# A change to a kernel

A Trainium2 kernel in Tile. Each change is traced through the code before it is run; then its result is given, and at the end why.

## The inputs

From the reference program:

~~~python
D_MODEL = 1024
BATCH = 1
SEQ = 256
DEPTH = 1
HEAD_DIM = 64
Q_BLOCK = 128
A_HEADS = 4
IDX_HEADS = 4
IDX_DIM = 32
DSA_TOPK = 256
B_HEADS = 4
N_NSA_KV = 6
CMP_BLOCK = 32
CMP_STRIDE = 16
CMP_HIDDEN = 256
SLC_BLOCK = 64
SLC_TOPN = 16
WINDOW = 512
FORCE_SCORE = 1e9
C_HEADS = 4
C_VDIM = 2 * HEAD_DIM
N_BUCKETS = 32
MAX_DISTANCE = 128
N_BIAS_HEADS = A_HEADS + B_HEADS + C_HEADS
N_EXPERTS = 32
TOP_K = 4
D_FF = D_MODEL
SWIGLU_LIMIT = 7.0
SWIGLU_ALPHA = 1.702
DN_ALPHA = (2 * DEPTH) ** 0.25
DN_BETA = (8 * DEPTH) ** -0.25
LN_EPS = 1e-5
A_W = A_HEADS * HEAD_DIM
B_W = B_HEADS * HEAD_DIM
C_W = C_HEADS * C_VDIM
IN_SIZES = (A_HEADS * HEAD_DIM, HEAD_DIM, HEAD_DIM,
            IDX_HEADS * IDX_DIM, IDX_DIM, IDX_HEADS,
            B_HEADS * HEAD_DIM, N_NSA_KV * HEAD_DIM, 3 * B_HEADS,
            C_HEADS * 2 * HEAD_DIM, C_HEADS * 2 * HEAD_DIM, C_W,
            3 * D_MODEL)
D_IN = sum(IN_SIZES)
kernel_name = "hybrid_dsa_nsa_diff_moe_deepnorm_adaln"
def setup_inputs(seed: int = 0) -> dict:
    key = jax.random.key(seed)
    ks = jax.random.split(key, 32)
    L, D = DEPTH, D_MODEL
    cmp_in = CMP_BLOCK * HEAD_DIM
    return {
        "x": _normal(ks[0], (BATCH, SEQ, D), 1.0),
        "c": _normal(ks[1], (BATCH, D), 1.0),
        "rel_bias": _normal(ks[2], (N_BUCKETS, N_BIAS_HEADS), 0.5),
        "mod_attn_w": _normal(ks[3], (L, D, 3 * D), 0.1 * D ** -0.5),
        "mod_attn_b": _normal(ks[4], (L, 3 * D), 0.02),
        "w_in": _normal(ks[5], (L, D, D_IN), D ** -0.5),
        "cmp_pos": _normal(ks[6], (L, 2, CMP_BLOCK, HEAD_DIM), 0.1),
        "cmp_w1": _normal(ks[7], (L, 2, cmp_in, CMP_HIDDEN), cmp_in ** -0.5),
        "cmp_w2": _normal(ks[8], (L, 2, CMP_HIDDEN, HEAD_DIM), CMP_HIDDEN ** -0.5),
        "diff_lambda": _normal(ks[9], (L, 4, HEAD_DIM), 0.1),
        "diff_norm_g": 1.0 + _normal(ks[10], (L, C_VDIM), 0.02),
        "w_branch_a": _normal(ks[11], (L, A_W, D), A_W ** -0.5),
        "w_branch_b": _normal(ks[12], (L, B_W, D), B_W ** -0.5),
        "w_branch_c": _normal(ks[13], (L, C_W, D), C_W ** -0.5),
        "w_out": _normal(ks[14], (L, D, D), DN_BETA * D ** -0.5),
        "ln1_g": 1.0 + _normal(ks[15], (L, D), 0.02),
        "ln1_b": _normal(ks[16], (L, D), 0.02),
        "mod_ffn_w": _normal(ks[17], (L, D, 3 * D), 0.1 * D ** -0.5),
        "mod_ffn_b": _normal(ks[18], (L, 3 * D), 0.02),
        "router_w": _normal(ks[19], (L, D, N_EXPERTS), D ** -0.5),
        "router_b": _normal(ks[20], (L, N_EXPERTS), 0.01),
        "exp_w_gu": _normal(ks[21], (L, N_EXPERTS, D, 2 * D_FF), D ** -0.5),
        "exp_b_gu": _normal(ks[22], (L, N_EXPERTS, 2 * D_FF), 0.02),
        "exp_w_down": _normal(ks[23], (L, N_EXPERTS, D_FF, D), DN_BETA * D_FF ** -0.5),
        "exp_b_down": _normal(ks[24], (L, N_EXPERTS, D), 0.02),
        "ln2_g": 1.0 + _normal(ks[25], (L, D), 0.02),
        "ln2_b": _normal(ks[26], (L, D), 0.02),
    }
def setup_inputs(seed=0):
    import zlib
    import numpy as np
    out = dict(_drawn_inputs(seed))
    spreads = {}
    factors = {'cmp_pos': 3.288,
     'diff_lambda': 5.356,
     'diff_norm_g': 6.158,
     'router_b': 4.155,
     'exp_b_gu': 8.0,
     'exp_b_down': 6.38,
     'ln2_g': 2.801,
     'ln2_b': 2.803}
    for name, (base, spread) in spreads.items():
        noise = np.random.default_rng([zlib.crc32(name.encode()), seed]).standard_normal(out[name].shape)
        drawn = base * np.exp(spread * noise) if base else spread * noise
        out[name] = __import__('jax').numpy.asarray(drawn.astype(out[name].dtype))
    for name, factor in factors.items():
        out[name] = (out[name] * factor).astype(out[name].dtype)
    return out
~~~

## The kernel

This version passes the check below. Parts that the changes do not touch are left out, as marked.

~~~python
import math
from contextlib import ExitStack
import numpy as np
import concourse.bass as bass
import concourse.tile as tile
from concourse import mybir
F32 = mybir.dt.float32
F32R = mybir.dt.float32r
I32 = mybir.dt.int32
AF = mybir.ActivationFunctionType
OP = mybir.AluOpType
AX = mybir.AxisListType
S = 256
D = 1024
NE = 32
LAM_INIT = 0.2
ALPHA = 2.0 ** 0.25
EPS = 1e-5
NEG = -1e30
TAKEN = -3e38
# ... lines 21 to 27 stand in the diff
def _constants():
    p = np.arange(128)[:, None]
    j = np.arange(128)[None, :]
    parts = [
        ("ident", (p == j)),
        ("upper", (p < j)),
        ("ones", np.ones((128, 128))),
        ("fold16", (p % 16 == np.arange(16)[None, :])),
        ("iota", np.where(j < CAP, j - BIG, 0.0) + 0 * p),
        ("diag", np.where(j <= p, 0.0, NEG)),
        ("cmp0", np.where(16 * np.arange(32)[None, :] + 31 <= p, 0.0, NEG)),
        ("cmp1", np.where((16 * np.arange(32)[None, :] + 31 <= p + 128) & (np.arange(32)[None, :] < 15), 0.0, NEG)),
        ("iota32", np.arange(32)[None, :] + 0 * p),
        ("key", 31 - np.arange(32)[None, :] + np.maximum(FIXED - np.arange(32)[None, :], 0) * 1e6 + 0 * p),
        ("swap", (j == (p + 64) % 128)),
        ("id32", (p % 32 == np.arange(32)[None, :])),
        ("row", p),
    ]
    first = ("upper", "fold16", "diag", "cmp0", "cmp1", "swap")
    groups = []
    for early in (False, True):
        at, arrays = 0, []
        for name, a in parts:
            if (name in first) == early:
                a = np.asarray(a, np.float32)
                CONSTS[name] = (early, at, a.shape[1])
                at += a.shape[1]
                arrays.append(a)
        groups.append(np.ascontiguousarray(np.concatenate(arrays, 1)))
    return groups
def _buckets():
    v = np.arange(384)
    d = 255 - v
    n = np.maximum(d, 0)
    nf = np.maximum(n, 1).astype(np.float32)
    large = 16 + (np.log(nf / np.float32(16)) / np.float32(math.log(8.0)) * np.float32(16)).astype(np.int32)
    b = np.where(n < 16, n, np.minimum(large, 31))
    one = np.zeros((33, 384), np.float32)
    one[b[d >= 0], v[d >= 0]] = 1.0
    one[32, d < 0] = NEG
    return one
class Stream:
    def __init__(self, nc, pool, ahead):
        self.nc, self.pool, self.ahead = nc, pool, ahead
        self.todo, self.loads, self.highs, self.lows, self.units, self.parts, self.at = [], 0, 0, 0, {}, {}, {}
        self.others, self.turn = [], 0
        self.small = None
    def half(self, kind):
        return self.small.tile([128, 1024], F32R, tag=kind, name=kind, bufs=PARTS)
    def place(self):
        return self.big.tile([128, 2048], F32, tag="place", name="raw", bufs=PARTS)
    def keep(self):
        many = len(self.others)
        at = next(j for j in ((self.turn + i) % many for i in range(many)) if self.others[j] == self.place)
        self.others = self.others[:at] + self.others[at + 1:]
        self.turn = (self.turn - (at < self.turn)) % len(self.others)
        return self.place()
    def buffer(self):
        if self.others:
            get = self.others[self.turn]
            self.turn = (self.turn + 1) % len(self.others)
            return get()
        return self.raw()
    def raw(self):
        return self.pool.tile([128, 2048], F32, tag="raw", name="raw", bufs=RAW)
    def unit(self, ap, m=None):
        n = ap.shape[-1]
        m = m or n // 2
        t = self.buffer()
        self.nc.sync.dma_start(out=t[:, :n], in_=ap)
        return t[:, :m], t[:, m:n]
    def add(self, key, get, n=2048, whole=False):
        self.at[key] = len(self.todo)
        self.todo.append((key, get, n, whole))
    def load(self, last):
        while self.loads <= min(last, len(self.todo) - 1):
            self.units[self.loads] = self.unit(self.todo[self.loads][1]())
            self.loads += 1
    def high(self, last):
        while self.highs <= min(last, 2 * len(self.todo) - 1):
            u, s = divmod(self.highs, 2)
            key, get, n, whole = self.todo[u]
            self.load(u)
            m = n // 2
            src = self.units[u][s]
            part = self.parts[self.highs] = [src, None, None, m]
# ... lines 114 to 118 left out
    def low(self, last):
        while self.lows <= min(last, self.highs - 1):
            part = self.parts[self.lows]
            src, hi, _, m = part
# ... lines 123 to 127 left out
    def ensure(self, half):
        while self.lows <= min(half, 2 * len(self.todo) - 1):
            self.high(self.lows)
            self.low(self.lows)
    def use(self, key, s):
        h = 2 * self.at[key] + s
# ... lines 134 to 138 left out
        src, hi, lo, m = self.parts.pop(h)
        return lambda a, w: (hi[:, a:a + w], lo[:, a:a + w])
def body(tc, A, taps=None):
# ... lines 142 to 144 left out
    with ctx:
        wp = ctx.enter_context(tc.tile_pool(name="w", bufs=1))
# ... lines 147 to 150 left out
        W = Stream(nc, wp, 3)
# ... lines 152 to 163 left out
        def add_units(key, unit, slots):
            for v in ((0, 4, 1, 5, 2, 6, 3, 7, 8, 10, 9, 11) if slots == 32 else range(12)):
                W.add((key, v), lambda v=v: unit(v), whole=True)
        def of(n, get):
            return n * [get]
        FIRST = (of(3, lambda: p8("raw", (128, 2048))) + of(2, lambda: s8((128, 2048), "raw"))
                 + of(RAW, W.raw) + of(PARTS, W.place)
# ... lines 171 to 183 left out
        g2d = dp.tile([1, D], F32, name="g2d")
        q = ctx.enter_context(tc.tile_pool(name="p1", bufs=1))
        parts = ExitStack()
        W.small = parts.enter_context(tc.tile_pool(name="parts", bufs=1))
        with ExitStack():
            def p8(name, shape=(128, 2, D)):
                return q.tile(list(shape), F32, tag="p8", name=name, bufs=4)
            def s4(name):
                return q.tile([128, D], F32, tag="s4", name=name, bufs=1)
            def s2(name, shape=(128, 512), dt=F32):
                return q.tile(list(shape), dt, tag="s2", name=name, bufs=11)
            def s1(name, shape):
                return q.tile(list(shape), F32, tag="s1", name=name, bufs=4)
# ... lines 197 to 207 left out
            moda = {0: W.unit(A["moda"][0])}
            nc.sync.dma_start(out=xT[:, 0:2], in_=A["xT"][:, 0:2])
            wg1 = {0: W.unit(A["wg1"][0], 896)}
# ... lines 211 to 216 left out
            dl = s1("dl", (128, 256))
            gC = sm("gC", (128, 128))
            rw = s1("rw", (128, 8, 32))
# ... lines 220 to 243 left out
            g1 = [ps() for _ in range(7)]
            g1w = {}
            def g1_prepare(k):
                r = moda.pop(k) if k in moda else W.unit(A["moda"][k])
                w = wg1.pop(k) if k in wg1 else W.unit(A["wg1"][k], 896)
# ... lines 249 to 257 left out
                ht = s1("ht", (128, S))
# ... lines 259 to 267 left out
                )):
                    hi, lo = W.half("hi"), W.half("lo")
# ... lines 270 to 278 left out
            def g1_multiply(k):
                for half in range(2):
                    hi, lo = g1w.pop((k, half))
# ... lines 282 to 309 left out
            W.add("u0", lambda: A["wu0"], 1664)
            SEQ = (("c", 0), ("cmp", 0), ("c", 1), ("cmp", 1), ("cmp", 2), ("c", 2), ("cmp", 3), ("c", 3))
            for name, u in SEQ:
                if name == "c":
                    W.add(("c", u), lambda u=u: A["wck"][u] if u < 2 else A["wcv"][u - 2])
                else:
                    W.add(("cmp", u), lambda u=u: A["cw1"][u // 2, u % 2])
            for u in range(12):
                W.add(("mg", u), lambda u=u: A["wmg"][u])
            for name, u in (("br", 0), ("br", 1), ("out", 0), ("br", 2), ("out", 1), ("br", 3), ("out", 2), ("out", 3)):
                W.add((name, u), lambda name=name, u=u: A["w" + name][u])
            W.ensure(2)
# ... lines 322 to 325 left out
            kvt = s1("kvt", (128, S))
# ... lines 327 to 343 left out
            for s in range(2):
                w = W.use("u0", s)
# ... lines 346 to 375 left out
            for h in range(4):
# ... lines 377 to 382 left out
                isc.append(t)
# ... lines 384 to 393 left out
            def take(rounds):
                for _ in range(rounds):
# ... lines 396 to 400 left out
            for j in range(2):
                blk, bs = s1("blk", (128, 16, 16)), s2("bs", (128, 16, 2, 16), F32R)
# ... lines 403 to 410 left out
                blks.append(bs)
            hb = ps()
            def compress(u):
                j, kh = divmod(u, 2)
                for s in range(2):
                    w = W.use(("cmp", u), s)
# ... lines 417 to 426 left out
            def keys(u):
                for s in range(2):
                    w = W.use(("c", u), s)
# ... lines 430 to 438 left out
            def values(u):
                if u == 0:
                    bb.extend([ps(), ps()])
                for s in range(2):
                    w = W.use(("c", 2 + u), s)
# ... lines 444 to 459 left out
            def compressed_0():
                chp.append(ps())
# ... lines 462 to 466 left out
            hidv = s1("hidv", (128, 2, 4, 32))
            POOL.memset(hidv, 0.0)
            vc = s1("vc", (128, 2, 128))
            POOL.memset(vc, 0.0)
            Pc = s1("Pc", (128, 2, 4, 32))
# ... lines 472 to 475 left out
            PcT = s1("PcT", (128, S))
# ... lines 477 to 538 left out
            def gate_half(u, s):
                w = W.use(("mg", u), s)
# ... lines 541 to 548 left out
            def gate_out(u):
                t = tgx[:, u] if u < 4 else s2("tg")
                ACT.activation(t, gbank.pop(u), AF.Tanh, scale=0.5)
                tg[u // 3, u % 3] = t
            R = {}
            def mod_row(r0, bias_row, done):
                state = {}
                def begin():
                    state["a"] = s4("acc")
                    POOL.memset(state["a"], 0.0)
                    POOL.dma_start(out=state["a"][0:1], in_=A["rows"][bias_row:bias_row + 1])
                def half(n):
                    if n % 2 == 0:
                        state["w"] = W.unit(A["modg"][r0 + n // 2])
# ... lines 563 to 565 left out
                def total():
# ... lines 567 to 570 left out
                return begin, half, total
# ... lines 572 to 579 left out
            def mod_column(n):
                k, s = divmod(n, 2)
                if s == 0:
                    state["w"] = W.unit(A["modf"][k])
# ... lines 584 to 587 left out
            for a, (begin, half, total) in enumerate(rows):
# ... lines 589 to 591 left out
                columns[2].append(total)
                rowtasks += halves_of + columns
            def row_task():
                for f in rowtasks.pop(0) if rowtasks else []:
# ... lines 596 to 600 left out
            class Map:
                def __init__(self, qb, base, kt, bt):
                    self.qb, self.base, self.kt, self.bt = qb, base, kt, bt
                def scores(self):
                    self.b = ps()
                    rows = slice(self.base, self.base + 64)
                    for i, a in SIDES:
                        mm(self.b[:, a], qT[rows, self.qb, i * 128:(i + 1) * 128], self.kt[rows, 0:128 * (i + 1)],
                           True, True, tile_position=(self.base, 0))
# ... lines 610 to 631 left out
            class PairMap(Map):
                def __init__(self, qb, e, kt, bt, v, o, first, last, gate, k):
                    super().__init__(qb, 64 * e, kt, bt)
                    self.e, self.v, self.o, self.first, self.last, self.gate, self.k = e, v, o, first, last, gate, k
# ... lines 636 to 639 left out
                def product(self):
                    if self.first:
# ... lines 642 to 644 left out
                    mm(o[:, 0:256], vpad[:, 0, a], self.PT[:, 0:256], self.first, False)
# ... lines 646 to 690 left out
            for pr in range(2):
                o = {}
                for n, (v, e) in enumerate(((1, 0), (1, 1), (2, 0), (2, 1))):
                    maps.append(PairMap(2 + pr, e, kT[:, v], plain(1, 2 * pr + e), v, o, n == 0, n == 3,
                                        bg[:, :, 2 * pr + e, v], 2 + pr))
            for pr in range(2):
                o = {}
                for e in range(2):
                    maps.append(PairMap(pr, e, kT[:, 0], chosen(2 * pr + e), 0, o, e == 0, e == 1, None, pr))
# ... lines 700 to 702 left out
            before.setdefault(1, []).append(compressed_3)
            before.setdefault(3, []).append(compressed_4)
            before.setdefault(4, []).append(compressed_5)
            before.setdefault(5, []).append(compressed_6)
            for h in range(4):
                before.setdefault(6 + h, []).append(lambda h=h: combine(h))
            before.setdefault(9, []).append(lambda: bias.__setitem__(2, bias_tile(2)))
# ... lines 710 to 712 left out
            def step_of(step):
                nonlocal pending
                for f in before.get(step, []):
# ... lines 716 to 719 left out
                def ensure():
                    if halves:
                        W.ensure(2 * W.at["mg", halves[0][0]] + halves[0][1] + W.ahead)
# ... lines 723 to 740 left out
                def gate():
                    nonlocal pending
                    if halves:
                        u, s = halves.pop(0)
# ... lines 745 to 747 left out
                def rows():
                    for _ in range(1 + (step % 3 == 0)):
# ... lines 750 to 762 left out
            for p in range(FIXED):
                add_units(p, lambda u, p=p: A["wexp"][p, u], 64)
            yb, mt = {}, {}
            def branch_half(dq, s):
                if s == 0:
                    yb[dq] = [ps(), ps(), ps()]
                w = W.use(("br", dq), s)
# ... lines 770 to 777 left out
            def rest(n):
                for _ in range(n):
                    row_task()
            def warm(n):
                z = ps()
                for _ in range(n):
                    mm(z[:, 0:128], C("ident"), C("ident"), True, True)
            with tc.manual_schedule(engines={mybir.EngineType.DVE, mybir.EngineType.Activation}):
# ... lines 786 to 807 left out
                rest(len(rowtasks))
# ... lines 809 to 828 left out
            def outs(dq, parts):
                mh, ml = mt[dq]
                if dq not in ow:
                    ow[dq] = [W.use(("out", dq), s) for s in range(2)]
# ... lines 833 to 839 left out
            rest(2)
# ... lines 841 to 843 left out
            rest(2)
# ... lines 845 to 847 left out
            rest(len(rowtasks))
            outs(2, [(0, 0), (0, 1), (1, 0)])
            merge(3)
            xr = s8([128, 2, D], "xr")
# ... lines 852 to 856 left out
            W.others = FIRST
            W.load(W.at[0, 0] + 4 + RAW)
# ... lines 859 to 864 left out
            x1 = s8([128, 2, D], "x1")
# ... lines 866 to 874 left out
            def spread(i):
                V.tensor_scalar(mv[i][:, 0:1], st[i][:, 0:1], st[i][:, 1:2], -1.0 / D, op0=OP.add, op1=OP.mult)
                ACT.activation(xr[:, i], x1[:, i], AF.Square, bias=mv[i][:, 0:1], accum_out=mv[i][:, 1:2])
                ACT.activation(rs[i][:, 0:1], mv[i][:, 1:2], AF.Sqrt, bias=eps[:], scale=1.0 / D)
# ... lines 879 to 909 left out
            W.big = ctx.enter_context(tc.tile_pool(name="places", bufs=1, reuse_waits="tile"))
            W.load(W.at[0, 0] + len(FIRST) - 3)
# ... lines 912 to 962 left out
        W.load(W.at[0, 0] + len(FIRST) - 1)
        W.others, W.turn = ROUND, 0
        def t2k(name, dt=F32):
            return s2(name, (128, 512), dt)
        def choose(sel, src, p, slots, past, engine=POOL):
            for i in range(2):
                out = sel[:, i].rearrange("p (r j) -> p r j", j=slots)
                iota = C("iota")[:, None, 0:slots].to_broadcast([128, 128 // slots, slots])
                if past:
                    engine.tensor_scalar(out, iota, src[:, i, p:p + 1], -float(past), op0=OP.subtract, op1=OP.is_equal)
                else:
                    engine.tensor_scalar(out, iota, src[:, i, p:p + 1], None, op0=OP.is_equal)
        first, side, last, turn = {}, {}, {}, {}
        def at(table, t, f):
            table.setdefault(t, []).append(f)
        def run(table, t):
            for f in table.pop(t, []):
                f()
        class Group:
            def __init__(self, src, members, past=0):
                self.src, self.members, self.past = src, members, past
                self.width = sum(n for p, n in members)
            def x(self, s, k):
                a = sum(n for p, n in self.members[:s])
                return self.X[k // 2][:, k % 2, a:a + self.members[s][1]]
            def choose(self, engine=POOL):
                self.X = [s15("X", (128, 2, 192)) for _ in range(4)]
                self.sel = s2("sel", (128, 2, 256))
                self.selT = [s1("selT", (128, 256)) for _ in self.members]
                self.wsl = q.tile([128, 2], F32, tag="wsl", name="wsl", bufs=2)
                for s, (p, n) in enumerate(self.members):
                    choose(self.sel[:, :, 128 * s:128 * s + 128], self.src, p, n, self.past, engine)
            def gather(self, t, c2):
                b = ps()
                n = self.members[0][1]
                for c in range(2):
                    for i in range(2):
                        sel = self.sel[:, i, 0:self.width]
                        if len(self.members) == 2 and n < 128:
                            sel = self.sel[:, i].rearrange("p (s j) -> p s j", s=2)[:, :, 0:n]
                        mm(b[:, c * self.width:(c + 1) * self.width],
                           xr[:, i, (2 * c2 + c) * 128:(2 * c2 + c + 1) * 128], sel, i == 0, i == 1)
                def out():
                    for c in range(2):
                        k = slice(2 * c2 + c, 2 * c2 + c + 1)
                        x, v = self.X[c2][:, c, 0:self.width], b[:, c * self.width:(c + 1) * self.width]
                        if c:
                            V.tensor_scalar(x, v, G2[:, k], B2[:, k], op0=OP.mult, op1=OP.add)
                        else:
                            ACT.activation(x, v, AF.Identity, bias=B2[:, k], scale=G2[:, k])
                at(side, t + 2, out)
            def slots(self, t):
                n = len(self.members)
                b = ps()
# ... lines 1017 to 1020 left out
                def out():
                    for s in range(n):
                        ACT.activation(self.selT[s], b[:, s * 256:s * 256 + 256], AF.Copy)
                at(side, t + 2, out)
            def weights(self, t):
                w = pqw if self.src is pq else ppw
                n = len(self.members)
                b = ps()
                for s, (p, _) in enumerate(self.members):
                    for i in range(2):
                        mm(b[:, s:s + 1], self.sel[:, i, s * 128:s * 128 + 128], w[:, i, p:p + 1], i == 0, i == 1)
                at(side, t + 2, lambda: V.tensor_copy(self.wsl[:, 0:n], b[:, 0:n]))
            def now(self):
                self.choose()
                for c2 in range(4):
                    self.gather(-2, c2)
                    run(side, 0)
                self.slots(-2)
                self.weights(-2)
                run(side, 0)
            def plan(self, t):
                at(side, t - 4, self.choose)
                for c2 in range(4):
                    at(turn, t + 1 + 6 * c2, lambda c2=c2: self.gather(t + 1 + 6 * c2, c2))
                at(turn, t + 29, lambda: self.slots(t + 29))
                at(turn, t + 31, lambda: self.weights(t + 31))
        acc = []
        class Expert:
            def __init__(self, G, slot, key, t0):
                self.G, self.slot, self.key, self.t0 = G, slot, key, t0
                self.place = G.members[slot][0]
                self.act, self.y = {}, {}
            def clipped(self, v, z, bias, gate):
                shape = [128, z.shape[1], z.shape[2]]
                V.tensor_tensor(v, z, bias[:, :, None].to_broadcast(shape), OP.add)
                if gate:
                    V.tensor_scalar(v, v, 7.0, None, op0=OP.min)
                else:
                    V.tensor_scalar(v, v, 7.0, -7.0, op0=OP.min, op1=OP.max)
            def weigh(self, y, t, n=None):
                z = t2k("y")
                w = self.G.wsl[:, self.slot:self.slot + 1]
                if late(self):
                    g = spread_rows["g2z"] if n is None else spread_rows[8][:, n * 512:n * 512 + 512]
                    at(side, t, lambda: V.scalar_tensor_tensor(z, y, w, g, op0=OP.mult, op1=OP.mult))
                else:
                    at(side, t, lambda: ACT.activation(z, y, AF.Copy, scale=w))
                return z
            def turned(self, gu):
                z = ps()
                for j in range(4):
                    PE.transpose(z[:, j * 128:(j + 1) * 128], gu[:, j * 128:(j + 1) * 128], C("ident"))
                return z
        class Wide(Expert):
            def step(self, h):
                v, s = divmod(h, 2)
                w = W.use((self.key, v), s)
                if v < 8:
                    f, r = divmod(v, 4)
                    if r == 0:
                        self.y[s] = ps()
                    for k2 in range(2):
                        mm(self.y[s], self.G.x(self.slot, 2 * r + k2), w(k2 * 512, 512), r + k2 == 0, r + k2 == 4)
                    if r == 3:
                        self.part(f, s, self.y[s])
                else:
                    r = v - 8
# ... lines 1088 to 1093 left out
                    if r == 3:
                        self.leave(s)
            def part(self, f, up, b):
                t = self.t0 + 8 * f + 7 + up
                gu = t2k("gu")
                at(side, t, lambda: ACT.activation(gu, b, AF.Copy))
                def turned():
                    z = self.turned(gu).rearrange("p (c s) -> p c s", c=4)
                    bias = biasT[:, self.place, :, f, up]
                    def gate():
                        self.gm, self.th = t2k("gm"), t2k("th")
                        self.clipped(self.gm.rearrange("p (c s) -> p c s", c=4), z, bias, True)
                        ACT.activation(self.th, self.gm, AF.Tanh, scale=0.851)
                    def both():
                        a = self.act[f] = t2k("an")
# ... lines 1109 to 1111 left out
                    at(side, t + 2, both if up else gate)
                at(turn, t, turned)
            def leave(self, n):
                t = self.t0 + 23 + n
                z = self.weigh(self.y[n], t, n)
                def scatter():
                    for i in range(2):
                        mm(acc[i][n], self.G.selT[self.slot][:, i * 128:(i + 1) * 128], z, False, False)
                at(turn, t + 1, scatter)
        class Split(Expert):
            def activation(self, z, m, slots, bias, t):
                gm, th, up = t2k("gm"), t2k("th"), t2k("up")
                a = t2k("an")
                z = z.rearrange("p (m e s) -> p m e s", m=m, e=2)
                def v(x):
                    return x[:, 0:256].rearrange("p (m s) -> p m s", m=m)
                def begin():
                    self.clipped(v(gm), z[:, :, 0], bias[0], True)
                    ACT.activation(th[:, 0:256], gm[:, 0:256], AF.Tanh, scale=0.851)
                    self.clipped(v(up), z[:, :, 1], bias[1], False)
                    V.scalar_tensor_tensor(gm[:, 0:256], up[:, 0:256], 1.0, gm[:, 0:256], op0=OP.add, op1=OP.mult)
                at(side, t, begin)
                at(side, t, lambda: V.scalar_tensor_tensor(a[:, 0:256], th[:, 0:256], 1.0, gm[:, 0:256],
                                                           op0=OP.add, op1=OP.mult))
                return a
            def leave(self):
                t = self.t0 + 24
                z = self.weigh(self.y, t)
                def scatter():
                    if not acc:
                        acc.extend([[ps(), ps()], [ps(), ps()]])
                    for i in range(2):
                        for n in range(2):
                            rows = slice(64 * n, 64 * n + 64)
                            mm(acc[i][n], self.G.selT[self.slot][rows, i * 128:(i + 1) * 128], z[rows],
# ... lines 1147 to 1155 stand in the diff
                if not odd:
                    return
                w = [W.use((self.key, v), s) for s in range(2)]
                if v < 8:
                    f, r = divmod(v, 4)
                    if r == 0:
                        self.b = ps()
                    b = self.b
                    for k2 in range(2):
                        for e in range(2):
                            mm(b[64 * e:64 * e + 64], self.G.x(self.slot, 2 * r + k2), w[e](k2 * 512, 512), r + k2 == 0, r + k2 == 4,
                               tile_position=(0, 64 * e))
                    if r == 3:
                        self.part(f, b)
                else:
                    r = v - 8
                    if r == 0:
                        self.y = ps()
                    for k2 in range(2):
                        c = 2 * (r % 2) + k2
                        for e in range(2):
                            mm(self.y[64 * e:64 * e + 64], self.act[r // 2][:, c * 64:c * 64 + 64], w[e](k2 * 512, 512),
                               r + k2 == 0, r + k2 == 4, tile_position=(0, 64 * e))
                    if r == 3:
                        self.leave()
            def part(self, f, b):
                t = self.t0 + 8 * f + 8
                gu = t2k("gu")
                at(side, t, lambda: ACT.activation(gu, b, AF.Copy))
                def turned():
                    self.act[f] = self.activation(self.turned(gu), 4, 64,
                                                  [biasT[:, self.place, :, f, e] for e in range(2)], t + 2)
                at(turn, t + 1, turned)
        class Few(Split):
            def step(self, h):
                r, rest = divmod(h, 4)
                if rest != 3:
                    return
                w = [W.use((self.key, v), s) for v in ((r, r + 4) if r < 4 else (r + 4, r + 6)) for s in range(2)]
                if r > 3:
                    w = [w[2 * (e % 2) + e // 2] for e in range(4)]
                if r in (0, 4):
                    self.b = ps()
                for k2 in range(2):
                    for e in range(4):
                        c = 2 * (r % 4) + k2
                        x = self.G.x(self.slot, c) if r < 4 else self.act[0][:, 64 * c + 32 * (e % 2):64 * c + 32 * (e % 2) + 32]
                        mm(self.b[32 * e:32 * e + 32], x, w[e](k2 * 512, 512), c == 0, c == (7 if r < 4 else 3),
                           tile_position=(0, 32 * e))
                if r == 3:
                    self.part(self.b)
                elif r == 5:
                    self.y = self.b
                    self.leave()
            def part(self, b):
                t = self.t0 + 16
                gu = t2k("gu")
                at(side, t, lambda: ACT.activation(gu, b, AF.Copy))
                def turned():
                    self.act[0] = self.activation(
                        self.turned(gu), 8, 32,
# ... lines 1217 to 1223 stand in the diff
                run(side, t)
# ... lines 1225 to 1231 stand in the diff
        run(side, 0)
        for c2 in range(1, 4):
            at(turn, 2 * c2 - 2, lambda c2=c2: G0.gather(2 * c2 - 2, c2))
        key = q.tile([128, 32], F32, name="key")
        kcol = q.tile([128, 2], F32, name="kcol")
        perm = q.tile([128, 32], F32, name="perm")
        pqw = q.tile([128, 2, 32], F32, name="pqw")
        ppw = q.tile([128, 2, FIXED], F32, name="ppw")
        biasT = s2("biasT", (128, 32, 4, 2, 2))
        order = q.tile([1, 33], I32, name="order")
        flag = q.tile([1, 4], F32, name="flag")
        ppT = s15("ppT", (64, S))
        pq = q.tile([128, 2, 32], F32, name="pq")
        at(turn, 9, lambda: G0.slots(9))
        at(turn, 10, lambda: G0.weights(10))
        def sort_1():
            kj = pq[:, 0]
            V.scalar_tensor_tensor(key, cnt, 32.0, C("key"), op0=OP.mult, op1=OP.add)
            V.scalar_tensor_tensor(kj, key, 1.0, C("id32"), op0=OP.mult, op1=OP.mult, accum_out=kcol[:, 0:1])
            V.scalar_tensor_tensor(kj, key, kcol[:, 0:1], C("ones")[:, 0:32], op0=OP.is_gt, op1=OP.mult,
                                   accum_out=kcol[:, 1:2])
            V.tensor_scalar(perm, C("iota32"), kcol[:, 1:2], None, op0=OP.is_equal)
            V.tensor_scalar(ppw, pp[:, :, 32:32 + FIXED], 0.5, None, op0=OP.mult)
            V.tensor_reduce(flag[:, 0:1], cnt[0:1, :], axis=AX.X, op=OP.max)
            V.tensor_scalar(flag[:, 0:1], flag[:, 0:1], float(CAP), None, op0=OP.is_gt)
            V.tensor_reduce(flag[:, 1:2], cnt[0:1, 0:FIXED], axis=AX.X, op=OP.max)
            V.tensor_scalar(flag[:, 1:2], flag[:, 1:2], 64.0, None, op0=OP.is_gt)
            V.tensor_tensor(flag[:, 0:1], flag[:, 0:1], flag[:, 1:2], OP.max)
        def sort_2():
# ... lines 1261 to 1266 left out
            def out():
                V.tensor_copy(order[:, 0:32], b[0:1, 0:32])
                for n, (p, slots) in enumerate(((WIDE, 64), (NARROW, 32))):
# ... lines 1270 to 1273 left out
            at(side, 7, out)
        def sort_3():
            for s in range(2):
# ... lines 1277 to 1281 left out
                def out(s=s, b=b):
# ... lines 1283 to 1285 left out
                    else:
                        V.tensor_copy(pq, b)
                at(side, 8, out)
        def sort_biases():
            for e in range(2):
# ... lines 1291 to 1297 left out
                at(side, 9, lambda e=e, b=b: V.tensor_copy(biasT[:, :, :, :, e].rearrange("p q c f -> p (c f) q"),
                                                           b[:, 0:256].rearrange("p (k q) -> p k q", k=8)))
        def load_4():
            acc_bias.append(s4("bdn"))
            nc.sync.dma_start(out=acc_bias[0][32:64], in_=A["bdn"])
        def sort_4():
            bdn = acc_bias[0]
            for i in range(2):
                for n in range(2):
                    mm(acc[i][n], ppT[32:64, i * 128:(i + 1) * 128], bdn[32:64, n * 512:(n + 1) * 512], False, False,
                       tile_position=(32, 0))
        acc_bias = []
        at(first, 35, load_4)
        at(side, 3, sort_1)
        at(turn, 5, sort_2)
        at(turn, 7, sort_3)
        at(turn, 8, sort_biases)
        at(turn, 39, sort_4)
        def rank_of(p):
            return nc.sync.value_load(order[0:1, p:p + 1], min_val=0, max_val=NE - 1)
        def add_place(key, p, slots):
            state = {}
            def unit(v):
                if "r" not in state:
                    state["r"] = rank_of(p)
                return A["wexp"][bass.ds(state["r"], 1), v].rearrange("a p c -> p (a c)")
            add_units(key, unit, slots)
# ... lines 1325 to 1333 stand in the diff
        for n, (G, s) in enumerate(places):
            p, slots = G.members[s]
            if n >= FIXED:
                add_place(p, p, slots)
            experts.append(KIND[slots](G, s, p, 24 * n))
        for n, (G, s) in enumerate(places):
            nxt = groups.index(G) + 1
            if nxt < len(groups) and s == 0:
                groups[nxt].plan(24 * n)
        spread_rows = {}
        def load_rows():
            r = spread_rows["in"] = s4("rows")
            nc.sync.dma_start(out=r[0:8], in_=A["rows"])
            nc.sync.dma_start(out=r[8:9], in_=g2d)
        def spread_row(j, n):
            b = ps()
            mm(b, C("ident", 9)[:, j:j + 1].to_broadcast([9, 128]), spread_rows["in"][0:9, n * 512:(n + 1) * 512],
               True, True)
            return b
        def first_norm(n, j, op):
            b = spread_row(j, n)
            def out():
                for i in range(2):
                    c = slice(n * 512, (n + 1) * 512)
                    V.tensor_tensor(x1[:, i, c], (xr if op == OP.mult else x1)[:, i, c], b, op)
            return out
        def keep_row(j, n):
            b = spread_row(j, n)
            if n == 0 and j != 7:
                spread_rows["8" if j == 8 else "67"] = W.keep()
            spread_rows[j] = spread_rows["8" if j == 8 else "67"][:, (j == 7) * D:(j == 7) * D + D]
            spread_rows["g2z"] = spread_rows["8"][:, D:D + 512]
            def out():
                ACT.activation(spread_rows[j][:, n * 512:(n + 1) * 512], b, AF.Copy)
                if j == 8:
                    rows = slice(64 * n, 64 * n + 64)
                    ACT.activation(spread_rows["g2z"][rows], b[rows], AF.Copy)
            return out
        def first_sum(i, n):
            c = slice(n * 512, (n + 1) * 512)
            z = t2k("y")
            V.tensor_mul(z, acc[i][n], spread_rows[8][:, c])
            V.scalar_tensor_tensor(x1[:, i, c], x1[:, i, c], ALPHA, z, op0=OP.mult, op1=OP.add)
        def plan_rows(t, f, *args):
# ... lines 1378 to 1400 stand in the diff
                todo = []
                for s, (p, n) in enumerate(members):
                    key = ("more", p, past)
                    add_place(key, p, n)
# ... lines 1405 to 1410 stand in the diff
        halves = (slice(0, 512), slice(512, 1024))
        def add(i, n):
            r, c = rr[i], halves[n]
            V.scalar_tensor_tensor(r[:, c], acc[i][n], 1.0, x1[:, i, c], op0=OP.mult, op1=OP.add,
                                   accum_out=st[i][:, n:n + 1])
        def spread(i):
            V.tensor_scalar(mv[i][:, 0:1], st[i][:, 0:1], st[i][:, 1:2], -1.0 / D, op0=OP.add, op1=OP.mult)
            ACT.activation(junk[i], rr[i], AF.Square, bias=mv[i][:, 0:1], accum_out=mv[i][:, 1:2])
            ACT.activation(rs[i][:, 0:1], mv[i][:, 1:2], AF.Sqrt, bias=eps[:], scale=1.0 / D)
        def finish(i, n, queue):
            r = rr[i][:, halves[n]]
            V.scalar_tensor_tensor(r, r, mv[i][:, 0:1], lng[:, halves[n]], op0=OP.add, op1=OP.mult)
            V.scalar_tensor_tensor(r, r, rs[i][:, 0:1], lnb[:, halves[n]], op0=OP.mult, op1=OP.add)
            queue.dma_start(out=A["out"][i][:, halves[n]], in_=r)
        ACT.activation(rs[0], eps.to_broadcast([128, 2]), AF.Sqrt)
        for i in range(2):
            add(i, 0)
            add(i, 1)
            spread(i)
        for i in range(2):
            V.reciprocal(rs[i][:, 0:1], rs[i][:, 0:1])
            finish(i, 0, nc.sync)
            finish(i, 1, nc.scalar if i else nc.sync)
def layouts(inp):
# ... lines 1435 to 1438 left out
    o["x"] = c(x.reshape(2, 128, D))
    o["xT"] = c(x.T.reshape(8, 128, S).transpose(1, 0, 2))
    o["crow"] = c(f["c"].reshape(D))
    o["ccol"] = c(f["c"].reshape(8, 128).T)
    ma = f["mod_attn_w"][0]
    o["moda"] = c(ma[:, :2048].T.reshape(2, 8, 128, D).transpose(1, 2, 0, 3).reshape(8, 128, 2048))
# ... lines 1445 to 1447 left out
    o["modf"] = c(mf[:, :2048].T.reshape(2, 8, 128, D).transpose(1, 2, 0, 3).reshape(8, 128, 2048))
    o["modg"] = c(np.concatenate([w.reshape(4, 2, 128, D).transpose(0, 2, 1, 3).reshape(4, 128, 2048) for w in rows_w]))
# ... lines 1450 to 1455 left out
    at = np.cumsum([0, 256, 64, 64, 128, 32, 4, 256, 384, 12, 512, 512, 512, 3072])
# ... lines 1457 to 1464 left out
    o["wmg"] = c(np.stack([kmaj(mg[:, g * D + d * 256:g * D + d * 256 + 256]) for d in range(4) for g in range(3)]))
# ... lines 1466 to 1480 left out
    gu = f["exp_w_gu"][0].reshape(NE, 4, 2, 128, 2, 512, 2).transpose(0, 4, 1, 3, 6, 2, 5).reshape(NE, 8, 128, 2048)
    dn = f["exp_w_down"][0].reshape(NE, 4, 2, 128, 2, 512).transpose(0, 1, 3, 4, 2, 5).reshape(NE, 4, 128, 2048)
    o["wexp"] = np.concatenate([gu, dn], 1)
    return o
def kernel(**inputs):
# ... lines 1486 to 1493 left out
    aps["out"] = nc.dram_tensor("out", (2, 128, D), F32, kind="ExternalOutput").ap()
# ... lines 1495 to 1497 left out
    return r.results[0]["out"].reshape(1, S, D)
~~~

## The check

Each version is built for the chip and then run in the instruction-level simulator with its race detector on. The run must end, and the outputs must be finite and agree with the reference within bounds. A version can fail by a data race, a semaphore race, a deadlock, NaN or inf, wrong values, a read of memory that it has not written, or a refusal by the build. The simulator fills memory that was never written with NaN and refuses most reads of bytes that still belong to an earlier tile. Tile gives a tile its slot at its first write; tiles of one tag take their slots in the order in which the code first writes them, while other ready work may be reordered; a deadlock over slots is found when the kernel is built.

## Change 1, to the kernel above

~~~diff
--- before.py
+++ after.py
@@ -21,7 +21,7 @@
 BIG = 1000.0
 CAP = 128
 FIXED = 2
-WIDE = 9
+WIDE = 8
 NARROW = 16
 RAW, PARTS = 5, 4
 CONSTS = {}
@@ -1147,9 +1147,9 @@
                                first_of_all(self), False, tile_position=(64 * n, 0))
                 at(turn, t + 1, scatter)
         def late(expert):
-            return isinstance(expert.key, tuple) or expert.key == experts[-1].key
+            return isinstance(expert.key, tuple) or expert.key in (experts[-2].key, experts[-1].key)
         def first_of_all(expert):
-            return expert.key in (0, experts[-1].key)
+            return expert.key in (0, experts[-2].key)
         class Narrow(Split):
             def step(self, h):
                 v, odd = divmod(h, 2)
@@ -1217,7 +1217,7 @@
                         [biasT[:, self.place].rearrange("p c f e -> p (c f) e")[:, :, e] for e in range(2)], t + 1)
                 at(turn, t, turned)
         KIND = {128: Wide, 64: Narrow, 32: Few}
-        def sweep(experts, total, base):
+        def sweep(experts, total, base, leave=None):
             for t in range(total + 2):
                 run(first, t)
                 W.load(base + t // 2 + 3)
@@ -1225,7 +1225,8 @@
                 run(last, t)
                 if t < total:
                     experts[t // 24].step(t % 24)
-                run(turn, t)
+                if t != leave:
+                    run(turn, t)
         G0 = Group(pp, [(1, 64), (0, 64)])
         G0.choose(V)
         G0.gather(-2, 0)
@@ -1325,9 +1326,11 @@
         def slots_of(p):
             return 64 if p < FIXED else 128 if p < WIDE else 64 if p < NARROW else 32
         by = {n: [(p, n) for p in range(FIXED, NE) if slots_of(p) == n] for n in KIND}
-        groups = [G0]
-        for heavy in (0, 1, 1, 0, 1, 1, 0, 1, 1, 0, 1, 0, 0, 0, 0):
-            groups.append(Group(pq, [by[128 if heavy else 32].pop(0), by[64 if heavy else 32].pop(0)]))
+        groups = [G0, Group(pq, [by[64].pop(0), by[64].pop(0)])]
+        while by[32]:
+            if by[128]:
+                groups.append(Group(pq, [by[128].pop(0), by[64].pop(0)]))
+            groups.append(Group(pq, [by[32].pop(0), by[32].pop(0)]))
         assert not any(by.values())
         places = [(G, s) for G in groups for s in reversed(range(len(G.members)))]
         experts = []
@@ -1378,23 +1381,24 @@
             at(turn, t, lambda: at(side, t + 2, f(*args)))
         end = 24 * len(experts)
         at(first, 60, load_rows)
-        at(first, end - 36, load_rows)
+        at(first, end - 60, load_rows)
         for n in range(2):
             plan_rows(64 + 4 * n, first_norm, n, 4, OP.mult)
             plan_rows(66 + 4 * n, first_norm, n, 5, OP.add)
             for m, j in enumerate((8, 6, 7)):
-                plan_rows((end - 30 + 2 * n) if j == 8 else (end - 26 + 4 * n + 2 * m), keep_row, j, n)
+                plan_rows((end - 54 + 2 * n) if j == 8 else (end - 36 + 4 * n + 2 * m), keep_row, j, n)
             for i in range(2):
-                at(side, end - 16 + 2 * i + 4 * n, lambda i=i, n=n: first_sum(i, n))
+                at(side, end - 40 + 2 * i + 4 * n, lambda i=i, n=n: first_sum(i, n))
         at(first, end - 34, lambda: more.append(nc.values_load(order[0:1, 32:33], min_val=0, max_val=1)))
         more = []
-        sweep(experts, end, W.at[0, 0])
+        sweep(experts, end, W.at[0, 0], end + 1)
+        last_scatter = turn.pop(end + 1)
         lng, lnb = (spread_rows[j] for j in (6, 7))
         W.others = []
         with tc.If(more[0] > 0):
             rest = [([(p, 128)], 64 + n * 128) for p in range(FIXED) for n in range(2)]
-            rest += [([(p, 128)], 128) for p in range(FIXED, WIDE)]
-            for a, b, n in ((WIDE, NARROW, 64), (NARROW, NE, 32)):
+            rest += [([(p, 128)], 128) for p in range(FIXED, WIDE)] + [([(WIDE, 128)], 64)]
+            for a, b, n in ((WIDE + 1, NARROW, 64), (NARROW, NE, 32)):
                 rest += [([(q, n) for q in range(p, min(p + 2, b))], n) for p in range(a, b, 2)]
             for members, past in rest:
                 G = Group(pq, members, past)
@@ -1405,6 +1409,8 @@
                     todo.append(KIND[n](G, s, key, 24 * s))
                 G.now()
                 sweep(todo, 24 * len(todo), W.at[todo[0].key, 0])
+        for f in last_scatter:
+            f()
         rr, junk = (W.buffer().rearrange("p (i d) -> p i d", i=2) for _ in range(2))
         rr, junk = [rr[:, i] for i in range(2)], [junk[:, i] for i in range(2)]
         st, mv, rs = ([q.tile([128, 2], F32, tag=t, name=t, bufs=2) for _ in range(2)] for t in ("st", "mv", "rs"))
~~~

### Trace

1. Hunks in order.
 - `WIDE = 8`: ranks 2..7 get 128 slots, 8..15 get 64, 16..31 get 32.
 - `late` and `first_of_all`: the last two experts are scaled by g2, and the restart of `acc` (4 PSUM banks) moves to `experts[-2]`.
 - `sweep` gets `leave`, which skips one `turn` slot.
 - `groups` is built by a loop, with a 64/64 pair second.
 - `load_rows` (tag s4), row 8, rows 6 and 7, and `first_sum` move earlier.
 - The overflow list gives rank 8 a 128-slot entry past 64.
 - `last_scatter` runs after the `tc.If`.

2. Do the lists come out empty? `by[128]` has 6 entries, `by[64]` 8, `by[32]` 16. The 64/64 pair takes ranks 8 and 9. The loop runs 8 times on `by[32]`; its first 6 trips each pop one 128 and one 64 (10..15). All lists end empty, so `assert not any(by.values())` holds. There are 1+1+6+8 = 16 groups and 32 experts, so `end` = 768. The last group holds ranks 30 and 31; `reversed` makes `experts[-2]` rank 31 and `experts[-1]` rank 30, both `Few`.

3. Does the 64/64 group fit its buffers? `gather` has `len(self.members) == 2 and n < 128`, so it reads `[:, :, 0:64]`, width 128; X is 192 wide. G0 has the same shape. `plan(24)` chooses at side 20. `pq` is written at side 8 and `biasT` at 9, so both come first. Gathers run at turns 25, 31, 37, 43, outputs by side 45, and the first use is at t = 49. The order holds.

4. PSUM pressure around it: `acc` keeps four banks, and four others are assumed, the pool line being left out. For the Narrow at t0 = 48, `first_norm` banks live over local 16–18, 18–20, 20–22, 22–24. At local 17 the live ones are y, the transposed z and one norm bank, three in all. At locals 5–9 there are `self.b` plus one of slots or weights. Narrow at t0 = 24 with gathers at local 1, 7, 13, 19 peaks at two (y or `self.b`, with z or a gather). Four is never exceeded.

5. Are the neighbours of Wide new? The heavy group runs Narrow, then Wide, then Few. At local 8 a Wide has the new y0, two transposes and the gather from 7: four banks. The old list also contained heavy followed by few, so this peak is not raised.

6. The restart of `acc`. `experts[-3]` has t0 = end-72 and scatters at turn t0+25 = end-47. `first_sum` reads `acc` at side end-40, -38, -36, -34. `experts[-2]` has t0 = end-48 and scatters with start at turn end-23. `experts[-1]` scatters with start False. Per the Trainium skill's PSUM page, a matmul with `first_mm` clears the bits of its bank and quadrants and overwrites. Each `acc[i][n]` is its own bank and gets one matmul per `Few`, so nothing else loses its sum. The read-before-overwrite order follows from Tile's tracked accesses of `acc`.

7. Is g2z there before its readers? `load_rows` traces at end-60. `keep_row` for j = 8 runs at turns end-54 and end-52, with ACT writes at side two steps later, end-52 and end-50. The lookup `spread_rows["g2z"]` happens in `leave`, at local h = 23, that is end-25. `first_sum` reads `spread_rows[8]` from end-40. Every byte of g2z used is written: rows 0..63 at n = 0, rows 64..127 at n = 1, 512 columns. Rows 6 and 7 read the same s4 tile until turn end-28; no other s4 tile follows. The first s4 "rows" tile is last read at turn 70. No clash there.

8. Banks at the moved rows. In `experts[-3]` at local 18–22: second `self.b` (from 19), gather (19–21), keep (18–20, then 20–22); three live. In `experts[-2]` rows 6 and 7 fall at local 14, 16, 18, 20, one or two live beside `self.b` and z. This closes by count.

9. `W.keep()` now takes a place earlier. At t = 714 loads reach unit 360; with four places the oldest occupant is at latest unit 357, consumed at step 715, before ACT's write at side 716. For rows 6 and 7 at t = 734, loads reach 370; with three places left the oldest could at worst be unit 368, consumed at step 739, after the ACT write traced at 736. Can that close a cycle? Step 739 needs `act[0]`, whose tanh is ACT work traced at 737. Whether the phase even occurs depends on `ROUND`, which is left out. No cycle is shown, though some risk stays.

10. Is the skipped turn exactly the last scatter? `leave` uses t = t0+24 = end, and puts `scatter` at turn end+1, traced at t = end-1. The sweep reaches t = end+1 and skips it, then `turn.pop(end + 1)` finds the list. Side end ran, so z exists. Nested sweeps start with no stale `turn` key and pass `leave=None`, so `t != leave` always holds.

11. Does holding z and `selT` over the `tc.If` starve tags? s1 has 4 slots: one is held (rank 30's `selT`) and an overflow group needs at most 2. s2 has 11: `biasT` and z are held. The overflow groups run one after another with no next group's `sel`, fewer than the main sweep's overlap. Slots come from a free pool: `biasT` and `acc` are likewise held while their tags go on turning. wsl was read at side end, before the block. So the held tiles leave enough.

12. Overflow coverage. Rank 8 holds 64 in the main sweep and positions 64..191 in `[([(WIDE, 128)], 64)]`. Rank 8 is the seventh unfixed, so its count is at most 1024/7 = 146. Rank 9 is at most 128 = 64+64. Ranks 2..7 cover 256. The enumeration `((WIDE, 64), (NARROW, 32))` moves with the constant; its flag body is left out. For `KIND[128]` the key is a tuple, so `late` is true and `weigh` uses `spread_rows[8]` with n, already written.

13. After the block, the scatter adds to `acc`, then `add` reads it. With or without the branch taken, `acc` was restarted at end-23 and the sum is complete. x1 holds the scaled earlier part since end-34.

14. Weighing: counts, ordering and values all close on printed lines. The riskiest new access is `last_scatter` reading z and `selT` after the conditional; the free slots of s1 and s2 and the pop of `end + 1` close it. The place phase in step 9 is the residual doubt, as a deadlock. The forecast is that the version passes.

Verdict before the run: it passes the check (chance of passing: 83 in 100).

### Result

The version deadlocked.

~~~text
DeadlockException: Deadlock detected!
Tile sel_7878 (needed by I-7873, BassTileConditionalBlock from kernel.py::1398) is waiting for a slot of tag 's2' of pool 'p1' (bufs=11); only 2 of that tag's slots are held (by biasT_3133, y_7871), but this control-flow block can't start until as many are free as its body uses.
If the tiles on a line above must be live at the same time, raise bufs= for their tag or give some of them another tag.
  line 1501, in kernel: with _tile.TileContext(nc) as tc:
~~~

## Why change 1 failed

Another version passed the same check. Against the failing version:

~~~diff
--- before.py
+++ after.py
@@ -71,20 +71,22 @@
         self.nc, self.pool, self.ahead = nc, pool, ahead
         self.todo, self.loads, self.highs, self.lows, self.units, self.parts, self.at = [], 0, 0, 0, {}, {}, {}
         self.others, self.turn = [], 0
-        self.small = None
+        self.small, self.want, self.kept = None, 0, []
     def half(self, kind):
         return self.small.tile([128, 1024], F32R, tag=kind, name=kind, bufs=PARTS)
     def place(self):
         return self.big.tile([128, 2048], F32, tag="place", name="raw", bufs=PARTS)
-    def keep(self):
-        many = len(self.others)
-        at = next(j for j in ((self.turn + i) % many for i in range(many)) if self.others[j] == self.place)
-        self.others = self.others[:at] + self.others[at + 1:]
-        self.turn = (self.turn - (at < self.turn)) % len(self.others)
-        return self.place()
+    def keep(self, n):
+        self.want, self.kept = n, []
     def buffer(self):
         if self.others:
             get = self.others[self.turn]
+            while self.want and get == self.place:
+                self.want -= 1
+                self.kept.append(get())
+                self.others = self.others[:self.turn] + self.others[self.turn + 1:]
+                self.turn %= len(self.others)
+                get = self.others[self.turn]
             self.turn = (self.turn + 1) % len(self.others)
             return get()
         return self.raw()
@@ -988,7 +990,8 @@
             def choose(self, engine=POOL):
                 self.X = [s15("X", (128, 2, 192)) for _ in range(4)]
                 self.sel = s2("sel", (128, 2, 256))
-                self.selT = [s1("selT", (128, 256)) for _ in self.members]
+                self.selT = [q.tile([128, 256], F32, name="selTl") if self.members[s][0] == last_place[0] and not self.past
+                             and s == 0 else s1("selT", (128, 256)) for s in range(len(self.members))]
                 self.wsl = q.tile([128, 2], F32, tag="wsl", name="wsl", bufs=2)
                 for s, (p, n) in enumerate(self.members):
                     choose(self.sel[:, :, 128 * s:128 * s + 128], self.src, p, n, self.past, engine)
@@ -1044,7 +1047,7 @@
                     at(turn, t + 1 + 6 * c2, lambda c2=c2: self.gather(t + 1 + 6 * c2, c2))
                 at(turn, t + 29, lambda: self.slots(t + 29))
                 at(turn, t + 31, lambda: self.weights(t + 31))
-        acc = []
+        acc, last_place = [], [None]
         class Expert:
             def __init__(self, G, slot, key, t0):
                 self.G, self.slot, self.key, self.t0 = G, slot, key, t0
@@ -1058,7 +1061,7 @@
                 else:
                     V.tensor_scalar(v, v, 7.0, -7.0, op0=OP.min, op1=OP.max)
             def weigh(self, y, t, n=None):
-                z = t2k("y")
+                z = W.kept[1][:, D + 512:] if self.key == experts[-1].key else t2k("y")
                 w = self.G.wsl[:, self.slot:self.slot + 1]
                 if late(self):
                     g = spread_rows["g2z"] if n is None else spread_rows[8][:, n * 512:n * 512 + 512]
@@ -1332,6 +1335,7 @@
                 groups.append(Group(pq, [by[128].pop(0), by[64].pop(0)]))
             groups.append(Group(pq, [by[32].pop(0), by[32].pop(0)]))
         assert not any(by.values())
+        last_place[0] = groups[-1].members[0][0]
         places = [(G, s) for G in groups for s in reversed(range(len(G.members)))]
         experts = []
         for n, (G, s) in enumerate(places):
@@ -1362,10 +1366,8 @@
             return out
         def keep_row(j, n):
             b = spread_row(j, n)
-            if n == 0 and j != 7:
-                spread_rows["8" if j == 8 else "67"] = W.keep()
-            spread_rows[j] = spread_rows["8" if j == 8 else "67"][:, (j == 7) * D:(j == 7) * D + D]
-            spread_rows["g2z"] = spread_rows["8"][:, D:D + 512]
+            spread_rows[j] = W.kept[j == 8][:, (j == 7) * D:(j == 7) * D + D]
+            spread_rows["g2z"] = W.kept[1][:, D:D + 512]
             def out():
                 ACT.activation(spread_rows[j][:, n * 512:(n + 1) * 512], b, AF.Copy)
                 if j == 8:
@@ -1382,6 +1384,7 @@
         end = 24 * len(experts)
         at(first, 60, load_rows)
         at(first, end - 60, load_rows)
+        at(first, end - 92, lambda: W.keep(2))
         for n in range(2):
             plan_rows(64 + 4 * n, first_norm, n, 4, OP.mult)
             plan_rows(66 + 4 * n, first_norm, n, 5, OP.add)
~~~

The rule comes from the message: a control-flow block starts only when as many slots of a tag are free "as its body uses". Here `with tc.If(more[0] > 0):` must find its `s2` slots while two of the 11 are held.

`biasT` is one, read by `clipped` in the body. The other is `y_7871`, which `weigh` makes with `z = t2k("y")` for the last expert. The sweep call with `end + 1` and `if t != leave:` skip its scatter, and `for f in last_scatter:` reads `z` only after the block. So `y` cannot be released until the block has run, and the block cannot start until it is released. Nine free slots are too few; with `biasT` alone held, ten sufficed before, so the need is likely ten.

The repair puts that `z` in `W.kept[1][:, D + 512:]`, columns 1536 to 2047 of a kept place, beside row 8 and `g2z`. The last `selT` likewise leaves tag `s1` for its own `selTl`, through `last_place`; the message names only `s2`, and no run shows whether `s1` would have failed too. The new `keep`, called at `end - 92`, supplies those places. This cures the cycle: neither `z` nor `selT`, which the deferred scatter carries across the block, now sits in a tag the body draws on.

On a chip. The build stops while the instructions are being ordered, so no program exists and nothing reaches a chip.

The trace in hindsight. Step 11 reached the right place and closed it wrongly. It said the overflow groups use "fewer than the main sweep's overlap" and that "Slots come from a free pool". That assumed the body takes slots one by one as tiles come and go. The `tc.If` block is ordered as one unit, so its whole need must be free at entry.

In this kernel the need is smaller than the count of tiles that the body writes: one overflow pair of `Few` alone writes `sel` and, twice, `gu`, `gm`, `th`, `up`, `an` and `y`, 13 tiles, yet ten free slots suffice in the passing versions. Before the change the last scatter ran in the main sweep, leaving only `biasT` held. The warning was that the block was known to start only with ten slots free, and the change leaves nine. The same reasoning for `s1` ("needs at most 2") is equally unsupported.

Step 14 then named those free slots as the closing line. Step 9's doubt, about `W.keep()` taking a place out of turn, is a different deadlock, which no run shows; in the passing version `buffer` takes a place only when the ring's turn reaches one.

To carry over. When a change moves a read past a `tc.If`, list the tiles that now live across it and, for each of their tags, compare the slots left free with what the block needs free at entry. Where that need is not known, a version that passed shows only that the slots free there were enough.
